# Transformer block with modulated norms, retention, sliding-window attention and gated feed-forward

A Trainium2 kernel in raw Bass, and a series of changes to it. Each change is traced through the code, then its result is given.

The kernel processes 256 tokens of 2048 channels with explicit semaphores between five engines. The sync engine streams weight chunks into eight `raw` slots. The scalar engine copies each chunk meant for `gemm` into one of four `split` slots as a high part, the vector engine stores the remainder as a low part, and the tensor engine's `gemm` accumulates three products per contraction tile into one half of `gemm_ps`. `raw_landed`, `high_ready`, `chunk_done` and `w_used` order the chunks, and `block_taken` counts how often each half of `gemm_ps` has been read out. The two pairs of `aux_ps` carry transposes, logits and attention products, ordered by `aux_filled` and `aux_freed`.

## The inputs

The reference program's inputs, by name, type and shape:

~~~text
x: float32 [1, 256, 2048]
c: float32 [1, 2048]
positions: int32 [1, 256]
w_ada: float32 [1, 2048, 12288]
b_ada: float32 [1, 12288]
norm_mix_gain: float32 [1, 2048]
w_in: float32 [1, 2048, 15360]
q_norm_gain: float32 [1, 64]
k_norm_gain: float32 [1, 64]
sinks: float32 [1, 32]
w_ret_out: float32 [1, 2048, 2048]
w_swa_out: float32 [1, 2048, 2048]
w_o: float32 [1, 2048, 2048]
norm_ffn_gain: float32 [1, 2048]
w_ffn_in: float32 [1, 2048, 11264]
w_ffn_out: float32 [1, 5632, 2048]
~~~

## The kernel

This version passes the check below. Parts that the changes do not touch are left out, as marked.

~~~python
from contextlib import ExitStack
import numpy as np
import concourse.bass as bass
from concourse import mybir
F32 = mybir.dt.float32
F32R = mybir.dt.float32r
I32 = mybir.dt.int32
ALU = mybir.AluOpType
ACT = mybir.ActivationFunctionType
AXX = mybir.AxisListType.X
P = 128
D = 2048
SEQ = 256
TT = SEQ // P
KT = D // P
CB = 512
CHUNK = 64
RH, RD = 8, 256
QH, KVH, HD = 32, 8, 64
D_FF = 5632
EPS = 1e-6
THETA = 10000.0
NEG = -1e30
KC = 2
CE = KC * CB
RAW = 8
SPL = 4
AHEAD = 3
NCH = KT // KC
C_RQ, C_RK, C_RV, C_RG = 0, D, 2 * D, 3 * D
C_AQ, C_AK, C_AV = 4 * D, 5 * D, 5 * D + KVH * HD
C_GA, C_GB = 5 * D + 2 * KVH * HD, 6 * D + 2 * KVH * HD
SHIFT1, SCALE1, GATE1, SHIFT2, SCALE2, GATE2 = range(6)
_TP = 2.0 * np.pi
# ... lines 35 to 37 left out
ROUND = float(1.5 * 2 ** 23)
ROUND_HI = ROUND * 2048.0
class At:
    def __init__(self, fixed, loops=()):
        self.fixed, self.loops = fixed, tuple(loops)
    def __add__(self, k):
        return At(self.fixed + k, self.loops)
    def over(self, reg, stride):
        return At(self.fixed, self.loops + ((reg, stride),)) if stride else self
    def value(self, times=1, per=1):
        v = (self.fixed // per) * times
        for reg, stride in self.loops:
            assert stride % per == 0
            v = reg * (stride // per * times) + v
        return v
    def slot(self, size):
        assert all(stride % size == 0 for _, stride in self.loops)
        return self.fixed % size
class Place:
    def __init__(self, n=0, w=0, b=0):
        self.n, self.w, self.b = [x if isinstance(x, At) else At(x) for x in (n, w, b)]
    def over(self, reg, n, w, b):
        return Place(self.n.over(reg, n), self.w.over(reg, w), self.b.over(reg, b))
    def after(self, block):
        return Place(self.n + block.raws, self.w + block.chunks, self.b + 1)
class Block:
    def __init__(self, weights, col, rows=0, chunks=NCH, ada=((), ())):
        self.weights, self.col, self.rows, self.chunks, self.ada = weights, col, rows, chunks, ada
        self.raws = chunks + len(ada[0]) + len(ada[1])
    def offset(self, k):
        return k + (len(self.ada[0]) if k >= 4 else 0)
    def ada_after(self, k):
        return self.ada[0] if k == 3 else self.ada[1] if k == 7 else ()
ADA0 = Place()
N_ADA0 = KT * 4
R_TRIPS, R_N, R_W, R_B = 4, 48, 32, 4
G_TRIPS, G_N, G_W, G_B = 3, 24, 16, 2
F_N, F_W, F_B = 16, 16, 2
def r_blocks(i):
    out = []
    for m, c in enumerate((C_RV, C_RQ, C_RK, C_RG)):
        ada = tuple([(s, SHIFT2 + s, i * 4 + m, h) for h in range(2)] for s in range(2))
        out.append(Block("w_in", (i + c // CB) * CB, ada=ada))
    return out
def gate_ada(acc, section, m):
    return tuple([(acc, section, m * 2 + g, h) for h in range(2)] for g in range(2))
def ffn_parts():
    n = D_FF // CB
    return [(4 * p, min(4, n - 4 * p)) for p in range(-(-n // 4))]
def sliding_window_fills(first0, first1):
    n, out = [first0, first1], {}
    def use(key, pair):
        n[pair] += 1
        out[key] = n[pair]
    def rest(g):
        for kind in "po":
            for t in range(2):
                use((kind, g, t), t)
# ... lines 96 to 103 left out
def hybrid_block_kernel(nc, x, c, positions, w_ada, b_ada, norm_mix_gain, w_in, q_norm_gain,
# ... lines 105 to 114 left out
    with ExitStack() as ctx:
        def sb(name, shape, dt=F32):
            return ctx.enter_context(nc.sbuf_tensor(name, shape, dt))
        def sem(name):
            return ctx.enter_context(nc.semaphore(name))
# ... lines 120 to 158 left out
        gemm_ps = ctx.enter_context(nc.psum_tensor("gemm_ps", [P, 2, TT, CB], F32))
        aux_ps = ctx.enter_context(nc.psum_tensor("aux_ps", [P, 2, 2 * CB], F32))
# ... lines 161 to 170 left out
        chunk_done = sem("chunk_done")
        w_used = sem("w_used")
        block_taken = [sem(f"block_taken{k}") for k in range(2)]
        aux_filled = [sem(f"aux_filled{k}") for k in range(2)]
        aux_freed = [sem(f"aux_freed{k}") for k in range(2)]
        dve_chain = sem("dve_chain")
        act_chain = sem("act_chain")
        vecs_ready = sem("vecs_ready")
        ss_ready = sem("ss_ready")
        ms_ready = sem("ms_ready")
        rstd_ready = sem("rstd_ready")
        norm_ready = sem("norm_ready")
        hT_high = sem("hT_high")
# ... lines 184 to 211 left out
            def trip(self, j):
                return [Block(self.w_out, j * CB, ada=gate_ada(self.a, self.section, j * 2 + 1)),
                        Block("w_in", j * CB + (self.col + CB), ada=gate_ada(self.a, self.section, j * 2 + 2))]
        GA = Gate(G0, C_GA, "w_ret_out", 0, GATE1)
# ... lines 216 to 220 left out
        GB = Gate(s_at[-1], C_GB, "w_swa_out", 1, GATE2)
# ... lines 222 to 234 left out
            def pair(self, j):
                col = (self.first + j) * CB if isinstance(j, int) else j * CB + self.first * CB
                return [Block("w_ffn_in", col), Block("w_ffn_in", col + D_FF)]
        parts, at = [], o_at[-1]
        for first, pairs in ffn_parts():
            parts.append(Part(at, first, pairs))
            at = parts[-1].out_at[-1]
        def shifted(loop, j):
            return Place(*[At(v.fixed - s, v.loops).over(j, s)
                           for v, s in ((loop.n, F_N), (loop.w, F_W), (loop.b, F_B))])
        def taken(b):
            return (b + 2).value(1, 2)
        AUX_R = (3, 3)
        AUX_GA = (AUX_R[0] + 8, AUX_R[1] + 8)
        AUX_S = (AUX_GA[0] + 2, AUX_GA[1] + 3)
        SW_FILL, AUX_GB = sliding_window_fills(AUX_S[0] + 1, AUX_S[1] + 1)
        AUX_O = (AUX_GB[0] + 2, AUX_GB[1] + 1)
        AUX_F = (AUX_O[0] + 4, AUX_O[1] + 5)
        block = ctx.enter_context(nc.Block())
        @block.sync
        def _(sp):
# ... lines 256 to 264 left out
            sp.dma_start(gains[:, 1, :], k_norm_gain.to_broadcast([P, HD])).then_inc(small_in[2], 16)
            sp.dma_start(sink_b[:, :], sinks.to_broadcast([P, QH])).then_inc(small_in[2], 16)
            sp.dma_start(res[:, :, :], x_v).then_inc(x_landed, 16)
            def load(n, src):
                if n.loops or n.fixed >= RAW:
                    sp.wait_ge(chunk_done, (n + (1 - RAW)).value())
                s = n.slot(RAW)
                dst = raw[:, s, :].rearrange("p (k n) -> p k n", k=src.shape[1])
                sp.dma_start(dst, src).then_inc(raw_landed[s], 16)
            def load_ada(n, section, kt, half):
                load(n, rows_v["w_ada"][:, bass.ds(kt, 1), section * D + half * CE:section * D + (half + 1) * CE])
# ... lines 276 to 284 left out
            def load_all(at, blks):
                for blk in blks:
                    load_block(at, blk)
                    at = at.after(blk)
            def load_mod(k, kt):
                sp.dma_start(raw[:, k, :].rearrange("p (k n) -> p k n", k=1),
                             rows_v["w_ada"][:, bass.ds(kt, 1), k % 4 * CE:(k % 4 + 1) * CE]).then_inc(raw_landed[k], 16)
            for k in range(RAW):
                load_mod(k, k // 4)
            with sp.Fori(1, N_ADA0 // RAW) as i:
                kts = [i * 2, i * 2 + 1]
                for k in range(RAW):
                    sp.wait_ge(chunk_done, i * RAW + (k + 1 - RAW))
                    load_mod(k, kts[k // 4])
            with sp.Fori(0, R_TRIPS) as i:
# ... lines 300 to 305 left out
            def load_gate(G):
                load_block(G.start, G.first)
                with sp.Fori(0, G_TRIPS) as j:
                    load_all(G.loop.over(j, G_N, G_W, G_B), G.trip(j))
                load_block(G.last_at, G.last)
# ... lines 311 to 328 left out
            for j in range(4):
                sp.wait_ge(out_ready, j + 1)
                sp.dma_start(out_v[:, :, j * CB:(j + 1) * CB], res[:, :, j * CB:(j + 1) * CB]).then_inc(stored, 16)
            sp.wait_ge(stored, 64)
        @block.gpsimd
        def _(pool):
            nc.gpsimd.memset(ident[:, :], 0.0).then_inc(consts_ready, 1)
            nc.gpsimd.memset(ones[:, :], 1.0).then_inc(consts_ready, 1)
            nc.gpsimd.memset(tmp[:, 0, 0:P], 0.0).then_inc(consts_ready, 1)
            pool.wait_ge(consts_ready, 1)
            nc.gpsimd.affine_select(out=ident[:, :], in_=ident[:, :], compare_op=ALU.not_equal, fill=1.0,
                                    base=0, pattern=[[-1, P]], channel_multiplier=1).then_inc(consts_ready, 1)
            nc.gpsimd.memset(minus_half[:, :], -0.5).then_inc(consts_ready, 1)
            zeroed = [0]
            def start_acc(a, section):
                nc.gpsimd.memset(acc[:, a, :], 0.0).then_inc(acc_zeroed, 1)
                zeroed[0] += 1
                pool.wait_ge(acc_zeroed, zeroed[0])
                pool.dma_start(acc[0:1, a, :], b_ada[:, section * D:(section + 1) * D]).then_inc(bias_landed, 16)
            def rsqrt(k, cols):
                pool.wait_ge(ms_ready, k)
                nc.gpsimd.tensor_tensor(rstd[:, 0:cols], msq[:, 0:cols], minus_half[:, 0:cols],
                                        ALU.pow).then_inc(rstd_ready, 1)
            start_acc(0, SHIFT1)
            start_acc(1, SCALE1)
            pool.wait_ge(consts_ready, 5)
            rsqrt(1, TT)
            pool.wait_ge(aux_filled[1], 1)
            start_acc(0, SHIFT2)
            start_acc(1, SCALE2)
            with pool.Fori(0, R_TRIPS) as i:
                rsqrt(i + 2, 4)
            pool.wait_ge(aux_filled[1], AUX_GA[1] + 1)
            start_acc(0, GATE1)
            start_acc(1, GATE2)
            pool.wait_ge(block_taken[s_at[0].b.slot(2)], taken(s_at[0].b))
            v = work[:, 3, :].rearrange("p (t n) -> p t n", t=TT)
            nc.gpsimd.tensor_copy(vmix[0:CHUNK, :], v[0:CHUNK, 1, :]).then_inc(vmix_ready, 1)
            pool.wait_ge(vmix_ready, 1)
            nc.gpsimd.tensor_copy(vmix[CHUNK:P, :], v[CHUNK:P, 0, :]).then_inc(vmix_ready, 1)
            pool.wait_ge(vmix_ready, 2)
            def square(k):
                b = s_at[1 + k].b
                pool.wait_ge(block_taken[b.slot(2)], taken(b))
                nc.gpsimd.tensor_tensor(tmp[:, 1, :], work[:, 0, :], work[:, 0, :], ALU.mult).then_inc(q_squared, 1)
            def normalise(k):
                pool.wait_ge(rden_ready, k + 1)
                p3 = probs[:, k % 2, :].rearrange("p (h j) -> p h j", h=8)
                nc.gpsimd.tensor_tensor(p3, p3, rden[:, k % 2, :].unsqueeze(2).to_broadcast([P, 8, P]),
                                        ALU.mult).then_inc(probs_ready, 1)
            square(0)
            rsqrt(R_TRIPS + 2, 16)
            for g in range(4):
                square(g + 1)
                rsqrt(R_TRIPS + 3 + g, 16)
                normalise(2 * g)
                normalise(2 * g + 1)
            rsqrt(R_TRIPS + 7, TT)
        @block.scalar
        def _(act):
            chain = [At(0)]
            def link(ins):
                ins.then_inc(act_chain, 1)
                chain[0] = chain[0] + 1
            def prep(at, blk, k):
                n, w = at.n + blk.offset(k), at.w + k
                s, r = w.slot(SPL), n.slot(RAW)
                act.wait_ge(raw_landed[r], (n + RAW).value(16, RAW))
                if w.loops or w.fixed >= SPL:
                    act.wait_ge(w_used, (w + (1 - SPL)).value())
                nc.scalar.activation(split[:, s, 0, :, :], raw[:, r, :].rearrange("p (k n) -> p k n", k=KC),
                                     ACT.Copy).then_inc(high_ready, 1)
            def step(at, blk, hooks=None, nxt=True):
                hooks = hooks or {}
                for k in range(AHEAD, blk.chunks + (AHEAD if nxt else 0)):
                    if k in hooks:
                        hooks[k]()
                    if k < blk.chunks:
                        prep(at, blk, k)
                    else:
                        prep(at.after(blk), FIRST, k - blk.chunks)
            def take(at, blk, out, func):
                act.wait_ge(w_used, (at.w + blk.chunks).value())
                q = at.b.slot(2)
                return nc.scalar.activation(out, gemm_ps[:, q, :, :], func).then_inc(block_taken[q], 1)
            def wslot(k):
                return work[:, k, :].rearrange("p (t n) -> p t n", t=TT)
            act.wait_ge(aux_filled[0], 1)
            nc.scalar.activation(vecs[:, 0, :], aux_ps[:, 0, 0:KT], ACT.Silu).then_inc(vecs_ready, 1)
            act.wait_ge(vecs_ready, 1)
            nc.scalar.activation(vecs[:, 1:3, :], aux_ps[:, 0, KT:3 * KT].rearrange("p (a b) -> p a b", a=2),
                                 ACT.Copy).then_inc(aux_freed[0], 1)
            act.wait_ge(ang_ready, 1)
            nc.scalar.activation(sin_r[:, :, :], work[:, 0, 0:SEQ].rearrange("p (t n) -> p t n", t=TT),
                                 ACT.Sin).then_inc(sin_ready, 1)
            nc.scalar.activation(work[:, 1, 0:SEQ], work[:, 0, 0:SEQ], ACT.Sin, scale=0.5).then_inc(sin_ready, 1)
            act.wait_ge(x_landed, 16)
            for t in range(TT):
                if t:
                    act.wait_ge(act_chain, t)
                link(nc.scalar.activation(gemm_ps[:, :, :, :].rearrange("p a b n -> p (a b n)"), res[:, t, :],
                                          ACT.Square, accum_out=ssum[:, t:t + 1]))
            act.wait_ge(act_chain, TT)
            nc.scalar.activation(xsum[:, :, 0], ssum[:, 0:TT], ACT.Copy).then_inc(ss_ready, 1)
            def high_h(k, fills):
                act.wait_ge(aux_freed[k % 2], fills[k % 4])
                g = k % 4
                nc.scalar.activation(hT[:, 0, 4 * g:4 * g + 4, :],
                                     tmp[:, k % 2, :].rearrange("p (k n) -> p k n", k=4),
                                     ACT.Copy).then_inc(hT_high, 1)
            FIRST = Block("", 0)
# ... lines 440 to 443 left out
            def high_split(dst, pair, filled, kt):
                act.wait_ge(aux_filled[pair], filled)
                nc.scalar.activation(dst[:, 0, bass.ds(kt, 4), :],
                                     aux_ps[:, pair, :].rearrange("p (k n) -> p k n", k=4),
                                     ACT.Copy).then_inc(split_high, 1)
# ... lines 449 to 452 left out
                def filled(pair, k):
                    return i * 2 + ((a0, a1)[pair] + k + 1)
# ... lines 455 to 462 left out
                def take_heads(pair, dst, k):
                    act.wait_ge(aux_filled[pair], filled(pair, 0))
                    nc.scalar.activation(heads[:, dst * 2 * CB:(dst + 1) * 2 * CB], aux_ps[:, pair, :],
                                         ACT.Copy).then_inc(aux_freed[pair], 1)
# ... lines 467 to 480 left out
            def gates(G, first_hooks):
                step(G.start, G.first, first_hooks)
                take(G.start, G.first, wslot(0), ACT.Sigmoid)
                with act.Fori(0, G_TRIPS) as j:
# ... lines 485 to 489 left out
                    step(at, bgt)
                    act.wait_ge(block_taken[bo_at.b.slot(2)], taken(bo_at.b))
                    take(at, bgt, wslot(0), ACT.Sigmoid)
            def take_gate_row(a, h, pair, filled):
                act.wait_ge(aux_filled[pair], filled)
                nc.scalar.activation(acc[:, a, h * CE:(h + 1) * CE], aux_ps[:, pair, :],
                                     ACT.Copy).then_inc(aux_freed[pair], 1)
# ... lines 497 to 504 left out
            def q_take(g):
                act.wait_ge(q_ready, g + 1)
                take(s_at[2 + g], s_blocks[2 + g], wslot(0), ACT.Copy)
            def take_kT(p):
                act.wait_ge(aux_filled[p], (a0, a1)[p] + 1)
                nc.scalar.activation(heads[:, p * 2 * CB:(p + 1) * 2 * CB], aux_ps[:, p, :],
                                     ACT.Copy).then_inc(aux_freed[p], 1)
            def take_qT(g):
                act.wait_ge(aux_filled[0], SW_FILL["q", g])
                nc.scalar.activation(work[:, 2, :], aux_ps[:, 0, :],
                                     ACT.Copy).then_inc(aux_freed[0], 1)
            def exps(g, t):
                act.wait_ge(max_ready, 2 * g + t + 1)
                if g:
                    act.wait_ge(aux_filled[t], SW_FILL["p", g - 1, t])
# ... lines 520 to 523 left out
                ins.then_inc(aux_freed[t], 1)
                nc.scalar.activation(esink[:, t, :], dsink[:, t, :], ACT.Exp).then_inc(exp_ready, 1)
            def take_pT(g, t):
                act.wait_ge(aux_filled[t], SW_FILL["p", g, t])
                if g:
                    act.wait_ge(o_high, 2 * g)
                nc.scalar.activation(probsT[:, t, :], aux_ps[:, t, :],
                                     ACT.Copy).then_inc(aux_freed[t], 1)
            def o_take(g, t):
                act.wait_ge(aux_filled[t], SW_FILL["o", g, t])
                nc.scalar.activation(zT[:, 0, 4 * g:4 * g + 4, t * P:(t + 1) * P],
                                     aux_ps[:, t, 0:CB].rearrange("p (k n) -> p k n", k=4),
                                     ACT.Copy).then_inc(o_high, 1)
            def take_pTs(g):
                take_pT(g, 0)
                take_pT(g, 1)
            def o_takes(g):
                o_take(g, 0)
                o_take(g, 1)
# ... lines 543 to 598 left out
            for p, part in enumerate(parts):
                def ffn_pair(at, j, k, T=None):
                    gate, up = part.pair(j)
                    step(at, gate, {8: T} if T else {})
                    act.wait_ge(block_taken[1], taken(at.b + -1))
                    take(at, gate, wslot(0), ACT.Silu)
                    at = at.after(gate)
# ... lines 606 to 616 left out
        def _(dve):
            chain = [At(0)]
            def link(ins):
                ins.then_inc(dve_chain, 1)
                chain[0] = chain[0] + 1
                return ins
            def settle():
                dve.wait_ge(dve_chain, chain[0].value())
            def low(at, blk, k):
                n, w = at.n + blk.offset(k), at.w + k
                s, r = w.slot(SPL), n.slot(RAW)
                dve.wait_ge(high_ready, (w + 1).value())
                nc.vector.tensor_tensor(split[:, s, 1, :, :], raw[:, r, :].rearrange("p (k n) -> p k n", k=KC),
                                        split[:, s, 0, :, :].bitcast(F32), ALU.subtract).then_inc(chunk_done, 1)
            def ada(n, a, kt, half):
                r = n.slot(RAW)
                dve.wait_ge(raw_landed[r], (n + RAW).value(16, RAW))
                dve.wait_ge(chunk_done, (n + (-3)).value())
                dst = acc[:, a, half * CE:(half + 1) * CE]
                nc.vector.scalar_tensor_tensor(out=dst, in0=raw[:, r, :], scalar=vecs[:, 0, bass.ds(kt, 1)],
                                               in1=dst, op0=ALU.mult, op1=ALU.add).then_inc(chunk_done, 1)
            def step(at, blk, hooks=None, nxt=True):
                hooks = hooks or {}
                for k in range(AHEAD, blk.chunks + (AHEAD if nxt else 0)):
                    if k in hooks:
                        hooks[k]()
                    if k >= blk.chunks:
                        low(at.after(blk), FIRST, k - blk.chunks)
                        continue
                    low(at, blk, k)
                    for m, (a, _, kt, half) in enumerate(blk.ada_after(k)):
                        ada(at.n + (blk.offset(k) + 1 + m), a, kt, half)
            FIRST = Block("", 0)
# ... lines 650 to 672 left out
            PI = 3.1415925
            nc.vector.tensor_scalar(ang, ang, PI, -PI, ALU.min, ALU.max).then_inc(ang_ready, 1)
            dve.wait_ge(sin_ready, 2)
            half_s = work[:, 1, 0:SEQ]
# ... lines 677 to 692 left out
            def mean_square(k, src, cols, width):
                nc.vector.tensor_scalar(msq[:, 0:cols], src, 1.0 / width, EPS,
                                        ALU.mult, ALU.add).then_inc(ms_ready, 1)
# ... lines 696 to 698 left out
            for t in range(TT):
                ins = nc.vector.tensor_scalar(res[:, t, :], res[:, t, :], rstd[:, t:t + 1], None, ALU.mult)
            ins.then_inc(norm_ready, 1)
            dve.wait_ge(vecs_ready, 1)
            dve.wait_ge(aux_freed[0], 1)
            dve.wait_ge(bias_landed, 32)
            with dve.Fori(0, KT // 4) as i:
                n = At(0).over(i, 16)
                for m in range(4):
                    for s in range(2):
                        for h in range(2):
                            k = 4 * m + 2 * s + h
                            dve.wait_ge(raw_landed[k % RAW], i * 32 + (16 * (k // RAW) + 16))
                            dve.wait_ge(chunk_done, i * 16 if k < 4 else (n + (k - 3)).value())
                            dst = acc[:, s, h * CE:(h + 1) * CE]
                            nc.vector.scalar_tensor_tensor(
                                out=dst, in0=raw[:, k % RAW, :], scalar=vecs[:, 0, bass.ds(i * 4 + m, 1)],
                                in1=dst, op0=ALU.mult, op1=ALU.add).then_inc(chunk_done, 1)
            def take_mod(k, filled, gain):
                dve.wait_ge(aux_filled[1], filled)
                link(nc.vector.tensor_copy(modB[:, :], aux_ps[:, 1, 0:KT]))
                link(nc.vector.scalar_tensor_tensor(out=modA[:, :], in0=aux_ps[:, 1, KT:2 * KT], scalar=1.0,
                                                    in1=vecs[:, gain, :], op0=ALU.add, op1=ALU.mult))
                settle()
                nc.vector.tensor_copy(den[:, 0, 0:1], modA[:, 0:1]).then_inc(aux_freed[1], 1)
# ... lines 724 to 735 left out
            def low_h(k):
                dve.wait_ge(hT_high, k + 1)
                g = k % 4
                nc.vector.tensor_tensor(hT[:, 1, 4 * g:4 * g + 4, :],
                                        tmp[:, k % 2, :].rearrange("p (k n) -> p k n", k=4),
                                        hT[:, 0, 4 * g:4 * g + 4, :].bitcast(F32),
                                        ALU.subtract).then_inc(hT_ready, 1)
            def affine_all(k0, fills):
                affine(k0, fills[0])
                for g in range(1, 4):
                    affine(k0 + g, fills[g])
                    low_h(k0 + g - 1)
                low_h(k0 + 3)
# ... lines 749 to 752 left out
            R_LINKS = 6
            with dve.Fori(0, R_TRIPS) as i:
# ... lines 755 to 759 left out
                def rope(slot, b):
                    dve.wait_ge(block_taken[b.slot(2)], taken(b))
                    xs = work[:, slot, :].rearrange("p (t h n) -> p t h n", t=TT, h=4)
                    for m, table in enumerate((cos_r, sin_r)):
# ... lines 764 to 791 left out
                dve.wait_ge(rstd_ready, i + 2)
                dve.wait_ge(block_taken[at.b.slot(2)], taken(at.b))
                for t in range(TT):
                    for hd in range(2):
# ... lines 796 to 803 left out
            def low_split(dst, k, pair, kt):
                dve.wait_ge(split_high, k)
                nc.vector.tensor_tensor(dst[:, 1, bass.ds(kt, 4), :],
                                        aux_ps[:, pair, :].rearrange("p (k n) -> p k n", k=4),
                                        dst[:, 0, bass.ds(kt, 4), :].bitcast(F32),
                                        ALU.subtract).then_inc(aux_freed[pair], 1)
            def own_take(at):
                dve.wait_ge(block_taken[at.b.slot(2)], taken(at.b))
            def merge(at, blk, j, k):
                dve.wait_ge(w_used, (at.w + blk.chunks).value())
                dve.wait_ge(block_taken[(at.b + -1).slot(2)], taken(at.b + -1))
                q = at.b.slot(2)
                dst = res[:, :, bass.ds(j * CB, CB)]
                sg = work[:, 0, :].rearrange("p (t n) -> p t n", t=TT)
                if k == 0:
                    nc.vector.tensor_tensor(dst, gemm_ps[:, q, :, :], sg, ALU.mult).then_inc(block_taken[q], 1)
                    return
                t3 = tmp[:, 0, :].rearrange("p (t n) -> p t n", t=TT)
                nc.vector.tensor_tensor(t3, gemm_ps[:, q, :, :], sg, ALU.mult).then_inc(block_taken[q], 1)
                own_take(at)
                nc.vector.tensor_tensor(dst, dst, t3, ALU.add).then_inc(merged, 1)
            def gates(G, first_hooks, k, last_hooks=None):
                step(G.start, G.first, first_hooks)
                with dve.Fori(0, G_TRIPS) as j:
# ... lines 828 to 839 left out
            def rms_begin(k):
                dve.wait_ge(q_squared, k + 1)
                link(nc.vector.tensor_reduce(ssum[:, 0:16], tmp[:, 1, :].rearrange("p (h n) -> p h n", n=HD),
                                             AXX, ALU.add))
                settle()
                mean_square(0, ssum[:, 0:16], 16, HD)
# ... lines 846 to 874 left out
            def maxima(g, t):
                dve.wait_ge(aux_filled[t], SW_FILL["l", g, t])
                L = aux_ps[:, t, :].rearrange("p (h j) -> p h j", h=8)
                if t == 0:
                    link(nc.vector.memset(L[0:CHUNK, :, CHUNK:P], NEG))
                    settle()
                link(nc.vector.tensor_reduce(smax[:, t, :], L, AXX, ALU.max))
                settle()
                sk = sink_b[:, 8 * g:8 * g + 8].rearrange("p (m e) -> p e m", e=2)
                top = smax[:, t, :].rearrange("p (e m) -> p e m", e=2)
                link(nc.vector.tensor_tensor(top, top, sk, ALU.max))
                settle()
                link(nc.vector.tensor_scalar(nmax[:, t, :], smax[:, t, :], -1.0, None, ALU.mult))
                nc.vector.tensor_tensor(dsink[:, t, :].rearrange("p (e m) -> p e m", e=2), sk, top, ALU.subtract).then_inc(max_ready, 1)
            def denominators(g, t):
                dve.wait_ge(exp_ready, 2 * g + t + 1)
                link(nc.vector.tensor_tensor(den[:, t, :], rowsum[:, t, :], esink[:, t, :], ALU.add))
                settle()
                nc.vector.reciprocal(rden[:, t, :], den[:, t, :]).then_inc(rden_ready, 1)
            def o_low(g, t):
                dve.wait_ge(o_high, 2 * g + t + 1)
                nc.vector.tensor_tensor(zT[:, 1, 4 * g:4 * g + 4, t * P:(t + 1) * P],
                                        aux_ps[:, t, 0:CB].rearrange("p (k n) -> p k n", k=4),
                                        zT[:, 0, 4 * g:4 * g + 4, t * P:(t + 1) * P].bitcast(F32),
                                        ALU.subtract).then_inc(aux_freed[t], 1)
            step(s_at[0], s_blocks[0])
            step(s_at[1], s_blocks[1])
# ... lines 902 to 931 left out
            merge(GB.last_at, GB.last, 3, 4)
            def gate_rows(k):
                dve.wait_ge(aux_freed[0], AUX_O[0] + k)
                dve.wait_ge(aux_freed[1], AUX_O[1] + 1 + k)
            for j in range(4):
                step(o_at[j], o_blocks[j], {6: lambda: low_split(hT, 8, 1, 12)} if j == 0 else {})
                dve.wait_ge(w_used, (o_at[j].w + NCH).value())
                if j == 0:
                    gate_rows(1)
                q = o_at[j].b.slot(2)
                t3 = tmp[:, 0, :].rearrange("p (t n) -> p t n", t=TT)
                nc.vector.tensor_tensor(
                    t3, gemm_ps[:, q, :, :],
                    acc[:, 0, j * CB:(j + 1) * CB].unsqueeze(1).to_broadcast([P, TT, CB]),
                    ALU.mult).then_inc(block_taken[q], 1)
                own_take(o_at[j])
                dve.wait_ge(x_again[j % 2], 16 * (j // 2 + 1))
# ... lines 949 to 957 left out
            for t in range(TT):
                ins = nc.vector.tensor_scalar(w4[:, t, :], res[:, t, :], rstd[:, t:t + 1], None, ALU.mult)
            ins.then_inc(norm_ready, 1)
            f0, f1 = AUX_F
            affine_all(4, [f0 - 1, f1 - 1, f0, f1])
            def glu(at, up, k):
                dve.wait_ge(w_used, (at.w + up.chunks).value())
                dve.wait_ge(block_taken[(at.b + -1).slot(2)], taken(at.b + -1))
                q = at.b.slot(2)
                dve.wait_ge(aux_filled[1], k + (f1 - 1))
                nc.vector.tensor_tensor(work[:, 1, :].rearrange("p (t n) -> p t n", t=TT), gemm_ps[:, q, :, :],
                                        work[:, 0, :].rearrange("p (t n) -> p t n", t=TT),
                                        ALU.mult).then_inc(block_taken[q], 1)
            splits = 8
            for p, part in enumerate(parts):
                def ffn_pair(at, j, k, T=None):
                    gate, up = part.pair(j)
                    step(at, gate, {9: T} if T else {})
                    at = at.after(gate)
                    step(at, up)
                    glu(at, up, k + 1)
# ... lines 979 to 981 left out
                             lambda: low_split(zT, j + splits, 1, j * 4 - 4))
                splits += part.pairs
                for m, (at_, blk) in enumerate(zip(part.out_at, part.outs)):
                    last = p == len(parts) - 1
                    hooks = {6: lambda: low_split(zT, splits, 1, 4 * part.pairs - 4)} if m == 0 else {}
                    step(at_, blk, hooks, nxt=not (last and m == 3))
                    dve.wait_ge(w_used, (at_.w + blk.chunks).value())
                    if p == 0 and m == 0:
                        gate_rows(2)
                    q = at_.b.slot(2)
                    t3 = tmp[:, 0, :].rearrange("p (t n) -> p t n", t=TT)
                    nc.vector.tensor_tensor(
                        t3, gemm_ps[:, q, :, :],
                        acc[:, 1, m * CB:(m + 1) * CB].unsqueeze(1).to_broadcast([P, TT, CB]),
                        ALU.mult).then_inc(block_taken[q], 1)
                    own_take(at_)
                    settle()
# ... lines 999 to 1003 left out
                        link(ins)
        @block.tensor
        def _(pe):
            def gemm(at, blk, src, hooks=None):
                hooks = hooks or {}
                q = at.b.slot(2)
                if at.b.loops or at.b.fixed >= 2:
                    pe.wait_ge(block_taken[q], at.b.value(1, 2))
                last_kt = blk.chunks * KC - 1
                for k in range(blk.chunks):
                    if k in hooks:
                        hooks[k]()
                    s = (at.w + k).slot(SPL)
                    pe.wait_ge(chunk_done, (at.n + (blk.offset(k) + 1)).value())
                    for m in range(KC):
                        kt = KC * k + m
                        for t in range(TT):
                            for a, b in ((0, 0), (0, 1), (1, 0)):
                                ins = nc.tensor.matmul(gemm_ps[:, q, t, :], src[:, a, kt, t * P:(t + 1) * P],
                                                       split[:, s, b, m, :], start=kt == 0 and a == 0 and b == 0,
                                                       stop=kt == last_kt and a == 1)
                    ins.then_inc(w_used, 1)
                if blk.chunks in hooks:
                    hooks[blk.chunks]()
            uses = [At(0), At(0)]
            def aux(pair):
                if uses[pair].loops or uses[pair].fixed:
                    pe.wait_ge(aux_freed[pair], uses[pair].value())
                uses[pair] = uses[pair] + 1
            def emptied(pair):
                pe.wait_ge(aux_freed[pair], uses[pair].value())
            def enter(reg, per_trip, first=0):
                before = [u.fixed for u in uses]
                for p in range(2):
                    uses[p] = At(before[p] - first * per_trip[p]).over(reg, per_trip[p])
                return before
            def leave(before, per_trip, trips):
                for p in range(2):
                    uses[p] = At(before[p] + per_trip[p] * trips)
# ... lines 1043 to 1049 left out
            def mod_columns(pair):
                aux(pair)
                for s in range(2):
                    for kt in range(KT):
                        ins = nc.tensor.matmul(aux_ps[:, pair, s * KT + kt:s * KT + kt + 1],
                                               acc[:, s, kt * P:(kt + 1) * P], ones[:, 0:1],
                                               start=True, stop=True)
                ins.then_inc(aux_filled[pair], 1)
            def gate_rows(pair, a, h):
                aux(pair)
                for m in range(2):
                    c0 = h * CE + m * CB
                    ins = nc.tensor.matmul(aux_ps[:, pair, m * CB:(m + 1) * CB], ones[:, :], acc[:, a, c0:c0 + CB],
                                           start=True, stop=True)
                ins.then_inc(aux_filled[pair], 1)
            pe.wait_ge(consts_ready, 4)
            pe.wait_ge(small_in[0], 48)
            aux(0)
            nc.tensor.transpose(aux_ps[:, 0, 0:P], tmp[:, 0, 0:P], ident[:, :]).then_inc(aux_filled[0], 1)
            pe.wait_ge(chunk_done, N_ADA0)
            mod_columns(1)
            pe.wait_ge(norm_ready, 1)
            for g in range(4):
                transpose_group(g % 2, res[:, :, 4 * g * P:4 * (g + 1) * P])
            pe.wait_ge(hT_ready, 4)
            with pe.Fori(0, R_TRIPS) as i:
                before = enter(i, (2, 2))
                at = R0.over(i, R_N, R_W, R_B)
                bv, bq, bk, bg = r_blocks(i)
                def heads_to_T(slot, pair, k):
                    pe.wait_ge(roped, i * 2 + (k + 1))
                    aux(pair)
                    for f in range(4):
# ... lines 1083 to 1098 left out
                def outputs():
                    emptied(0)
                    pe.wait_ge(block_taken[v_at.slot(2)], taken(v_at))
                    aux(1)
                    for t in range(TT):
# ... lines 1104 to 1120 left out
            def split_group(pair, src, kt):
                transpose_group(pair, src[:, :, kt * P:(kt + 4) * P])
            def gates_z(G, first_hooks, done, last_hooks=None):
                gemm(G.start, G.first, hT, first_hooks)
                done()
# ... lines 1126 to 1131 left out
            def first_y():
                emptied(1)
# ... lines 1134 to 1138 left out
            def keys_to_T():
                pe.wait_ge(q_ready, 1)
                kd = work[:, 1:3, :].rearrange("p t n -> p (t n)")
                for p in range(2):
# ... lines 1143 to 1152 left out
            def queries_to_T(g):
                pe.wait_ge(q_ready, g + 2)
                aux(0)
                for f in range(4):
# ... lines 1157 to 1160 left out
            def logits(g):
                emptied(0)
                emptied(1)
                for t in range(TT):
                    aux(t)
                    L = aux_ps[:, t, :].rearrange("p (h j) -> p h j", h=8)
                    for h in range(8):
                        s = h % 2 * HD
                        kv = 2 * g + h // 4
                        for par in range(2):
                            q0 = t * P + par * CHUNK
                            lhsT = qT[s:s + HD, h // 2, q0:q0 + CHUNK]
                            o = L[par * CHUNK:(par + 1) * CHUNK, h % 2 * 4 + h // 2, :]
                            if par == 1:
                                keys = ((0, t * P, P),)
                            elif t == 1:
                                keys = ((0, P, CHUNK), (CHUNK, CHUNK, CHUNK))
                            else:
                                keys = ((0, 0, CHUNK),)
# ... lines 1180 to 1183 left out
            def probs_to_T(g, t):
                pe.wait_ge(probs_ready, 2 * g + t + 1)
                aux(t)
                for h in range(8):
# ... lines 1188 to 1190 left out
            def attend(g, t):
                pe.wait_ge(vmix_ready, 2)
                aux(t)
                pT = probsT[:, t, :].rearrange("p (h n) -> p h n", h=8)
                o = aux_ps[:, t, 0:CB].rearrange("p (k n) -> p k n", k=4)
                for par in range(2):
                    for kvl in range(2):
# ... lines 1198 to 1202 left out
                        else:
                            v = work[0:CHUNK, 3, v0:v0 + HD]
                        rows = CHUNK if (t, par) == (0, 0) else P
                        for e in range(2):
                            ins = nc.tensor.matmul(
                                o[e * HD:(e + 1) * HD, 2 * kvl:2 * kvl + 2, par * CHUNK:(par + 1) * CHUNK], v,
                                pT[0:rows, 4 * e + 2 * kvl:4 * e + 2 * kvl + 2, par * CHUNK:(par + 1) * CHUNK],
                                start=True, stop=True)
                ins.then_inc(aux_filled[t], 1)
            def probs_all(g):
                probs_to_T(g, 0)
                probs_to_T(g, 1)
            def attend_all(g):
                attend(g, 0)
                attend(g, 1)
# ... lines 1218 to 1223 left out
            def last_gb():
                probs_all(3)
                attend_all(3)
                emptied(0)
                emptied(1)
            gates_z(GB, {3: lambda: probs_all(2), 5: lambda: (attend_all(2), queries_to_T(3)),
                         7: lambda: logits(3), 8: last_gb},
                    lambda: None,
                    {2: lambda: (pe.wait_ge(merged, 3), split_group(0, res, 0)),
                     4: lambda: split_group(1, res, 4),
                     6: lambda: split_group(0, res, 8)})
            def last_merged():
                pe.wait_ge(merged, 4)
                split_group(1, res, 12)
            emptied(0)
# ... lines 1239 to 1245 left out
            gemm(o_at[3], o_blocks[3], hT)
            pe.wait_ge(norm_ready, 2)
            w4 = work[:, :, :].rearrange("p a n -> p (a n)").rearrange("p (t n) -> p t n", t=TT)
            for g in range(4):
                split_group(g % 2, w4, 4 * g)
            pe.wait_ge(hT_ready, 8)
            act3 = work[:, 1, :].rearrange("p (t n) -> p t n", t=TT)
            for p, part in enumerate(parts):
# ... lines 1254 to 1256 left out
                with pe.Fori(1, part.pairs) as j:
# ... lines 1258 to 1260 left out
                    def group():
                        pe.wait_ge(block_taken[1], taken(at.b + -1))
                        transpose_group(1, act3)
                    gemm(at, gate, hT, {4: group})
                    gemm(at.after(gate), up, hT)
                leave(before, (0, 1), part.pairs - 1)
                def last_group():
                    pe.wait_ge(block_taken[1], taken(part.out_at[0].b + -1))
                    transpose_group(1, act3)
                for m, (at_, blk) in enumerate(zip(part.out_at, part.outs)):
# ... lines 1271 to 1281 left out
_INS = ["x", "c", "positions", "w_ada", "b_ada", "norm_mix_gain", "w_in", "q_norm_gain", "k_norm_gain",
        "sinks", "w_ret_out", "w_swa_out", "w_o", "norm_ffn_gain", "w_ffn_in", "w_ffn_out"]
def kernel(**inputs):
# ... lines 1285 to 1290 left out
    for name, a in given + [("inv_freq", inv_freq), ("decay", decay)]:
        arrays[f"in_{name}"] = a
        args.append(nc.dram_tensor(f"in_{name}", a.shape, mybir.dt.from_np(a.dtype), kind="ExternalInput").ap())
    out = nc.dram_tensor("out", (1, SEQ, D), F32, kind="ExternalOutput").ap()
# ... lines 1295 to 1298 left out
~~~

## The check

Each version is built for the chip and then run in the instruction-level simulator with its race detector on. The run must end, and the outputs must be finite and agree with the reference within bounds. A version can fail by a data race (a PSUM bank conflict among them), a semaphore race, a deadlock, NaN or inf, wrong values, a read of memory that it has not written, or a refusal by the build. The simulator fills memory that was never written with NaN and refuses most reads of bytes that still belong to an earlier tile.

## Change 1, to the kernel above

~~~diff
--- before.py
+++ after.py
@@ -243,7 +243,7 @@
             return Place(*[At(v.fixed - s, v.loops).over(j, s)
                            for v, s in ((loop.n, F_N), (loop.w, F_W), (loop.b, F_B))])
         def taken(b):
-            return (b + 2).value(1, 2)
+            return (b + 4).value(1, 2)
         AUX_R = (3, 3)
         AUX_GA = (AUX_R[0] + 8, AUX_R[1] + 8)
         AUX_S = (AUX_GA[0] + 2, AUX_GA[1] + 3)
@@ -386,16 +386,12 @@
             rsqrt(R_TRIPS + 7, TT)
         @block.scalar
         def _(act):
-            chain = [At(0)]
-            def link(ins):
-                ins.then_inc(act_chain, 1)
-                chain[0] = chain[0] + 1
             def prep(at, blk, k):
                 n, w = at.n + blk.offset(k), at.w + k
                 s, r = w.slot(SPL), n.slot(RAW)
                 act.wait_ge(raw_landed[r], (n + RAW).value(16, RAW))
                 if w.loops or w.fixed >= SPL:
-                    act.wait_ge(w_used, (w + (1 - SPL)).value())
+                    act.wait_ge(w_used, (w + (2 - SPL)).value())
                 nc.scalar.activation(split[:, s, 0, :, :], raw[:, r, :].rearrange("p (k n) -> p k n", k=KC),
                                      ACT.Copy).then_inc(high_ready, 1)
             def step(at, blk, hooks=None, nxt=True):
@@ -408,7 +404,7 @@
                     else:
                         prep(at.after(blk), FIRST, k - blk.chunks)
             def take(at, blk, out, func):
-                act.wait_ge(w_used, (at.w + blk.chunks).value())
+                act.wait_ge(w_used, (at.w + (blk.chunks + 1)).value())
                 q = at.b.slot(2)
                 return nc.scalar.activation(out, gemm_ps[:, q, :, :], func).then_inc(block_taken[q], 1)
             def wslot(k):
@@ -424,11 +420,9 @@
             nc.scalar.activation(work[:, 1, 0:SEQ], work[:, 0, 0:SEQ], ACT.Sin, scale=0.5).then_inc(sin_ready, 1)
             act.wait_ge(x_landed, 16)
             for t in range(TT):
-                if t:
-                    act.wait_ge(act_chain, t)
-                link(nc.scalar.activation(gemm_ps[:, :, :, :].rearrange("p a b n -> p (a b n)"), res[:, t, :],
-                                          ACT.Square, accum_out=ssum[:, t:t + 1]))
-            act.wait_ge(act_chain, TT)
+                nc.scalar.activation(gemm_ps[:, :, :, :].rearrange("p a b n -> p (a b n)"), res[:, t, :],
+                                     ACT.Square, accum_out=ssum[:, t:t + 1]).then_inc(block_taken[t], 1)
+                act.wait_ge(block_taken[t], 1)
             nc.scalar.activation(xsum[:, :, 0], ssum[:, 0:TT], ACT.Copy).then_inc(ss_ready, 1)
             def high_h(k, fills):
                 act.wait_ge(aux_freed[k % 2], fills[k % 4])
@@ -702,18 +696,21 @@
             dve.wait_ge(vecs_ready, 1)
             dve.wait_ge(aux_freed[0], 1)
             dve.wait_ge(bias_landed, 32)
-            with dve.Fori(0, KT // 4) as i:
-                n = At(0).over(i, 16)
+            def sums(i):
                 for m in range(4):
                     for s in range(2):
                         for h in range(2):
                             k = 4 * m + 2 * s + h
                             dve.wait_ge(raw_landed[k % RAW], i * 32 + (16 * (k // RAW) + 16))
-                            dve.wait_ge(chunk_done, i * 16 if k < 4 else (n + (k - 3)).value())
+                            if k >= 4 or not isinstance(i, int):
+                                dve.wait_ge(chunk_done, i * 16 + (k - 3))
                             dst = acc[:, s, h * CE:(h + 1) * CE]
                             nc.vector.scalar_tensor_tensor(
                                 out=dst, in0=raw[:, k % RAW, :], scalar=vecs[:, 0, bass.ds(i * 4 + m, 1)],
                                 in1=dst, op0=ALU.mult, op1=ALU.add).then_inc(chunk_done, 1)
+            sums(0)
+            with dve.Fori(1, KT // 4) as i:
+                sums(i)
             def take_mod(k, filled, gain):
                 dve.wait_ge(aux_filled[1], filled)
                 link(nc.vector.tensor_copy(modB[:, :], aux_ps[:, 1, 0:KT]))
@@ -810,7 +807,7 @@
             def own_take(at):
                 dve.wait_ge(block_taken[at.b.slot(2)], taken(at.b))
             def merge(at, blk, j, k):
-                dve.wait_ge(w_used, (at.w + blk.chunks).value())
+                dve.wait_ge(w_used, (at.w + (blk.chunks + 1)).value())
                 dve.wait_ge(block_taken[(at.b + -1).slot(2)], taken(at.b + -1))
                 q = at.b.slot(2)
                 dst = res[:, :, bass.ds(j * CB, CB)]
@@ -935,7 +932,7 @@
                 dve.wait_ge(aux_freed[1], AUX_O[1] + 1 + k)
             for j in range(4):
                 step(o_at[j], o_blocks[j], {6: lambda: low_split(hT, 8, 1, 12)} if j == 0 else {})
-                dve.wait_ge(w_used, (o_at[j].w + NCH).value())
+                dve.wait_ge(w_used, (o_at[j].w + (NCH + 1)).value())
                 if j == 0:
                     gate_rows(1)
                 q = o_at[j].b.slot(2)
@@ -961,7 +958,7 @@
             f0, f1 = AUX_F
             affine_all(4, [f0 - 1, f1 - 1, f0, f1])
             def glu(at, up, k):
-                dve.wait_ge(w_used, (at.w + up.chunks).value())
+                dve.wait_ge(w_used, (at.w + (up.chunks + 1)).value())
                 dve.wait_ge(block_taken[(at.b + -1).slot(2)], taken(at.b + -1))
                 q = at.b.slot(2)
                 dve.wait_ge(aux_filled[1], k + (f1 - 1))
@@ -985,7 +982,7 @@
                     last = p == len(parts) - 1
                     hooks = {6: lambda: low_split(zT, splits, 1, 4 * part.pairs - 4)} if m == 0 else {}
                     step(at_, blk, hooks, nxt=not (last and m == 3))
-                    dve.wait_ge(w_used, (at_.w + blk.chunks).value())
+                    dve.wait_ge(w_used, (at_.w + (blk.chunks + 1)).value())
                     if p == 0 and m == 0:
                         gate_rows(2)
                     q = at_.b.slot(2)
@@ -1007,8 +1004,7 @@
             def gemm(at, blk, src, hooks=None):
                 hooks = hooks or {}
                 q = at.b.slot(2)
-                if at.b.loops or at.b.fixed >= 2:
-                    pe.wait_ge(block_taken[q], at.b.value(1, 2))
+                pe.wait_ge(block_taken[q], taken(at.b + -2))
                 last_kt = blk.chunks * KC - 1
                 for k in range(blk.chunks):
                     if k in hooks:
@@ -1066,6 +1062,8 @@
             pe.wait_ge(small_in[0], 48)
             aux(0)
             nc.tensor.transpose(aux_ps[:, 0, 0:P], tmp[:, 0, 0:P], ident[:, :]).then_inc(aux_filled[0], 1)
+            nc.tensor.transpose(aux_ps[:, 1, 0:P], ident[:, :], ident[:, :]).then_inc(w_used, 1)
+            pe.wait_ge(w_used, 1)
             pe.wait_ge(chunk_done, N_ADA0)
             mod_columns(1)
             pe.wait_ge(norm_ready, 1)
~~~

The change raises w_used and block_taken by one through an added transpose and the Square activations, raises the waits shown to match, removes the act_chain use shown, and peels a trip as sums(0). Two things are to be checked: whether every wait on w_used and block_taken counts the added increment, and whether sums orders each update of an acc slice after the previous update of that slice.

The added transpose brings `w_used` to 1 before any `gemm`, so chunk w is finished at count w + 2. The slot of chunk w was last read by chunk w - 4, finished at w - 2, which is `w + (2 - SPL)`. A block's last chunk is finished at `at.w + blk.chunks + 1`, the count `take`, `merge`, `glu` and the output loops ask for. Each Square adds 1 to one `block_taken`, so block b is taken at b // 2 + 2, which is `(b + 4).value(1, 2)`. In `gemm`, `taken(at.b + -2)` is b // 2 + 1, the count after block b - 2 or, for b below 2, after the Square that increments that `block_taken`. `act.wait_ge(block_taken[t], 1)` follows each Square and orders the next one and the read of `ssum`.

In `sums`, the acc slice repeats every four k, so update 16i + k follows update 16i + k - 4, which makes increment 16i + k - 3. The wait is `i * 16 + (k - 3)`, exactly that. The peeled trip skips it only for k < 4, which have no earlier update and follow `bias_landed`. One and three trips give the 64 of `N_ADA0`.

Verdict: it passes the check.

Result: the version passed the check.

## Change 2, on top of change 1

This one passes the check and is taken as given; later changes start from it.

~~~diff
--- before.py
+++ after.py
@@ -174,7 +174,6 @@
         aux_filled = [sem(f"aux_filled{k}") for k in range(2)]
         aux_freed = [sem(f"aux_freed{k}") for k in range(2)]
         dve_chain = sem("dve_chain")
-        act_chain = sem("act_chain")
         vecs_ready = sem("vecs_ready")
         ss_ready = sem("ss_ready")
         ms_ready = sem("ms_ready")
~~~

## Change 3, on top of change 2

~~~diff
--- before.py
+++ after.py
@@ -390,7 +390,7 @@
                 s, r = w.slot(SPL), n.slot(RAW)
                 act.wait_ge(raw_landed[r], (n + RAW).value(16, RAW))
                 if w.loops or w.fixed >= SPL:
-                    act.wait_ge(w_used, (w + (2 - SPL)).value())
+                    act.wait_ge(w_used, (w + (1 - SPL)).value())
                 nc.scalar.activation(split[:, s, 0, :, :], raw[:, r, :].rearrange("p (k n) -> p k n", k=KC),
                                      ACT.Copy).then_inc(high_ready, 1)
             def step(at, blk, hooks=None, nxt=True):
@@ -403,7 +403,7 @@
                     else:
                         prep(at.after(blk), FIRST, k - blk.chunks)
             def take(at, blk, out, func):
-                act.wait_ge(w_used, (at.w + (blk.chunks + 1)).value())
+                act.wait_ge(w_used, (at.w + blk.chunks).value())
                 q = at.b.slot(2)
                 return nc.scalar.activation(out, gemm_ps[:, q, :, :], func).then_inc(block_taken[q], 1)
             def wslot(k):
~~~

The change lowers by one the w_used counts that prep and take wait for on the scalar engine; the transpose that increments w_used at the start stays. Two things are to be checked: whether prep overwrites a slot of split only after the matmuls reading that slot are done, and whether take reads gemm_ps only after the last chunk of its block is accumulated.

The transpose at the start leaves `w_used` at 1, and each `gemm` chunk adds 1, so a count of n means n - 1 finished chunks. `prep` now waits for `w + (1 - SPL)`, that is w - 3, which covers chunks 0 to w - 5. The slot w % 4 was filled for chunk w - 4, and that chunk is not among them. At w = 4 the wait is for 1, which the transpose meets alone. The scalar engine then writes chunk 4 into `split[:, 0, 0, :, :]`, while the matmuls of chunk 0 read `split[:, s, b, m, :]` with s = 0. Their wait on `chunk_done` is for chunk 0's low part and does not concern the later write. Read and write of slot 0 are unordered, and the matmuls of chunk 0 can use chunk 4's weights.

`take` waits for `at.w + blk.chunks`, which now means seven of eight chunks, so it can read `gemm_ps` during the last one. This second fault is met later: the first `take` follows a `step` whose preparations include chunk 4.

Verdict: it fails with a data race.

Result: the version failed with a data race.

~~~text
RaceCondition: Single-core race (core 0)
READ(split) without proper synchronization with prior op WRITE(split) which is Activation instruction #16, but this READ is only synchronized with Activation instructions through #14.
Prior Instruction I-2109 : ACT Activation wait:S[w_used]>=R[Activation_tmp_2106] out=[dt.float32r@split_set:[[8192, 128], [1, 1024]]] in=[dt.float32@raw_set+6144:[[8192, 128], [1, 1024]], 0, 1, 0] func=ActivationFunctionType.Copy  update:S[high_ready]++1
Current Instruction I-6026 :  PE Matmult wait:S[chunk_done]>=R[PE_tmp_6023] out=[dt.float32@gemm_ps_set:[[2048, 128], [1, 512]]] in=[dt.float32r@split_set:[[8192, 128], [1, 512]], dt.float32r@hT_set:[[8192, 128], [1, 128]]] start_tensor_calc=True stop_tensor_calc=False tile_size=(128, 128) tile_position=(0, 0) 
  F
~~~

## Change 4, on top of change 2

~~~diff
--- before.py
+++ after.py
@@ -931,7 +931,7 @@
                 dve.wait_ge(aux_freed[1], AUX_O[1] + 1 + k)
             for j in range(4):
                 step(o_at[j], o_blocks[j], {6: lambda: low_split(hT, 8, 1, 12)} if j == 0 else {})
-                dve.wait_ge(w_used, (o_at[j].w + (NCH + 1)).value())
+                dve.wait_ge(w_used, (o_at[j].w + NCH).value())
                 if j == 0:
                     gate_rows(1)
                 q = o_at[j].b.slot(2)
@@ -957,7 +957,7 @@
             f0, f1 = AUX_F
             affine_all(4, [f0 - 1, f1 - 1, f0, f1])
             def glu(at, up, k):
-                dve.wait_ge(w_used, (at.w + (up.chunks + 1)).value())
+                dve.wait_ge(w_used, (at.w + up.chunks).value())
                 dve.wait_ge(block_taken[(at.b + -1).slot(2)], taken(at.b + -1))
                 q = at.b.slot(2)
                 dve.wait_ge(aux_filled[1], k + (f1 - 1))
~~~

The change lowers by one the w_used counts awaited by the vector engine in the o_blocks loop and in glu, leaving the other w_used waits as they are. Two things are to be checked: whether the o_blocks loop reads gemm_ps only after the last chunk's matmuls are done, and whether glu's waits together cover the last chunk of up before gemm_ps is read.

The added transpose holds `w_used` at 1 before the first `gemm`, and each chunk adds 1. A count of `o_at[j].w + NCH` therefore means that chunks 0 to 6 of the block's eight are done. The `step` before it gives no more: its last `low` needs `prep` of chunk w + 10, and that asks `w_used` for w + 10 - 2, the same w + 8. For j = 0, `gate_rows(1)` waits on `aux_freed`, which counts readers of `aux_ps`. The multiply then reads both banks of `gemm_ps[:, q, :, :]`, unordered with the matmuls of chunk 7 that write them. The Trainium skill (PSUM — Partial Sum Buffer) makes a TensorE write and a VectorE read in one bank and quadrant at once a collision.

`glu` now waits for seven chunks of `up`. Its `block_taken` wait covers the gate block, and `aux_filled[1]` counts fills of `aux_ps`, which `group` issues inside the gate's `gemm`, ahead of `up`. The same fault stands there, but the `o_blocks` loop runs first.

Verdict: it fails with a data race.

Result: the version failed with a data race.

~~~text
PsumBankConflict: PSUM bank conflict (core 0): DVE READ(gemm_ps) and the earlier PE WRITE(gemm_ps) both use PSUM bank 0, partitions 0-31, and nothing orders them: the earlier instruction is PE instruction #4363 and engine DVE is only synchronized with PE instructions through #4354. Two engines may not access one 2048-byte PSUM bank within the same 32-partition quadrant at the same time, reads included and whether or not their bytes overlap (here partitions 0-127 on PE and 0-127 on DVE): the bank is one single-ported RAM per partition and the hardware does not arbitrate. On trn2 the NEFF runs to completion and NRT reports TRAINIUM_NC_ERROR_TYPE_PSUM_COLLISION (NRT_EXEC_COMPLETED_WITH_ERR, code 1004), a colliding read can return corrupted data and a colliding Activation or DVE write is mostly dropped; measured for every pairing of a PE write, an Activation read or write and a DVE read or write in one block, clean across quadrants and across banks. Order the two with a semaphore wait, or put them on different banks. (neuron-cc's scheduler fences such pairs, in a pass concourse does not run; Tile serializes the accesses to each PSUM bank.)
[cut]
~~~
